# Weight-slot assignment in the runtime overflow branch of the expert layer

A Trainium2 kernel in Tile, reviewed for correctness before it was run.

## The reference

~~~python
import jax, jax.numpy as jnp
from jax import lax
import numpy as np
D_MODEL = 1024
BATCH = 1
SEQ = 512
DEPTH = 1
HEAD_DIM = 64
N_ATTN_HEADS = 8
ATTN_WIDTH = N_ATTN_HEADS * HEAD_DIM
N_SGU_GROUPS = 8
SGU_GROUP_DIM = 64
SGU_WIDTH = N_SGU_GROUPS * SGU_GROUP_DIM
MIX_WIDTH = ATTN_WIDTH + SGU_WIDTH
IN_WIDTH = 3 * ATTN_WIDTH + 2 * SGU_WIDTH
DILATION_PATTERNS = ((128, 1), (512, 4), (2048, 16))
SGU_CHUNK = 128
ROPE_THETA = 500000.0
ROT_DIM = HEAD_DIM // 4
N_GROUPS = 4
EXPERTS_PER_GROUP = 8
TOP_K = 2
EXPERT_FF = 256
LN_EPS = 1e-5
NEG_INF = -1e30
DEEPNORM_ALPHA = (2 * DEPTH) ** 0.25
DEEPNORM_BETA = (8 * DEPTH) ** -0.25
kernel_name = "hybrid_dilated_attn_sgu_hmoe_deepnorm"
def layer_norm(x, g, b):
    xf = x.astype(jnp.float32)
    mu = jnp.mean(xf, -1, keepdims=True)
    xc = xf - mu
    var = jnp.mean(xc * xc, -1, keepdims=True)
    return xc * lax.rsqrt(var + LN_EPS) * g.astype(jnp.float32) + b.astype(jnp.float32)
def rope_tables(positions):
    inv = ROPE_THETA ** (-jnp.arange(0, ROT_DIM, 2, dtype=jnp.float32) / ROT_DIM)
    ang = positions.astype(jnp.float32)[..., None] * inv
    return jnp.cos(ang)[:, :, None, :], jnp.sin(ang)[:, :, None, :]
def apply_partial_rope(t, cos, sin):
    half = ROT_DIM // 2
    t1, t2 = t[..., :half], t[..., half:ROT_DIM]
    return jnp.concatenate([t1 * cos - t2 * sin, t2 * cos + t1 * sin, t[..., ROT_DIM:]], -1)
def dilated_window_attention(q, k, v, window, dilation):
    B, S, H, Dh = q.shape
    d = dilation
    L = S // d
    w_sub = window // d
    blk = min(w_sub, L)
    nb = -(-L // blk)
    Lp = nb * blk
    def to_blocks(t):
        t = t.reshape(B, L, d, H, Dh)
        t = jnp.pad(t, ((0, 0), (0, Lp - L), (0, 0), (0, 0), (0, 0)))
        return t.reshape(B, nb, blk, d, H, Dh)
    qb, kb, vb = to_blocks(q), to_blocks(k), to_blocks(v)
    def with_prev(t):
        prev = jnp.pad(t, ((0, 0), (1, 0), (0, 0), (0, 0), (0, 0), (0, 0)))[:, :nb]
        return jnp.concatenate([prev, t], axis=2)
    kk, vv = with_prev(kb), with_prev(vb)
    s = jnp.einsum('bnqrhe,bnkrhe->bnrhqk', qb, kk) * (Dh ** -0.5)
    qi = jnp.arange(blk)[:, None]
    kj = jnp.arange(2 * blk)[None, :]
    dist = qi + blk - kj
    key_pos = jnp.arange(nb)[:, None, None] * blk - blk + kj[None]
    valid = (dist >= 0) & (dist <= w_sub) & (key_pos >= 0)
    valid = valid[None, :, None, None]
    s = jnp.where(valid, s, NEG_INF)
    m = jnp.max(s, -1)
    p = jnp.where(valid, jnp.exp(s - m[..., None]), 0.0)
    l = jnp.sum(p, -1)
    m_t = jnp.moveaxis(m, -1, 2)
    l_t = jnp.moveaxis(l, -1, 2)
    o = jnp.einsum('bnrhqk,bnkrhe->bnqrhe', p, vv) / l_t[..., None]
    o = o.reshape(B, Lp, d, H, Dh)[:, :L].reshape(B, S, H, Dh)
    m_t = m_t.reshape(B, Lp, d, H)[:, :L].reshape(B, S, H)
    l_t = l_t.reshape(B, Lp, d, H)[:, :L].reshape(B, S, H)
    return o, m_t, l_t
def dilated_mixture_attention(q, k, v):
    res = [dilated_window_attention(q, k, v, w, d) for (w, d) in DILATION_PATTERNS]
    m_all = jnp.stack([r[1] for r in res], 0)
    l_all = jnp.stack([r[2] for r in res], 0)
    o_all = jnp.stack([r[0] for r in res], 0)
    wts = l_all * jnp.exp(m_all - jnp.max(m_all, 0, keepdims=True))
    o = jnp.sum(wts[..., None] * o_all, 0) / jnp.sum(wts, 0)[..., None]
    B, S, H, Dh = q.shape
    return o.reshape(B, S, H * Dh)
def spatial_gating(u, vs, ln_g, ln_b, w_spatial, b_spatial):
    B, S, _ = u.shape
    u = jax.nn.gelu(u.astype(jnp.float32), approximate=False)
    vs = layer_norm(jax.nn.gelu(vs.astype(jnp.float32), approximate=False), ln_g, ln_b)
    vc = vs.reshape(B, S // SGU_CHUNK, SGU_CHUNK, N_SGU_GROUPS, SGU_GROUP_DIM)
    causal = jnp.tril(jnp.ones((SGU_CHUNK, SGU_CHUNK), jnp.float32))
    w = w_spatial.astype(jnp.float32) * causal
    z = jnp.einsum('gts,bcsge->bctge', w, vc)
    z = z + b_spatial.astype(jnp.float32).T[None, None, :, :, None]
    return u * z.reshape(B, S, SGU_WIDTH)
def hierarchical_moe(h, w_group, b_group, w_expert, b_expert, w_gate_up, w_down):
    B, S, D = h.shape
    t = h.reshape(B * S, D)
    g_logits = (t @ w_group + b_group).astype(jnp.float32)
    p_group = jax.nn.softmax(g_logits, -1)
    g_onehot = jax.nn.one_hot(jnp.argmax(g_logits, -1), N_GROUPS, dtype=jnp.float32)
    p_sel = jnp.sum(p_group * g_onehot, -1)
    e_logits = (jnp.einsum('td,gde->tge', t, w_expert) + b_expert).astype(jnp.float32)
    e_sel = jnp.einsum('tge,tg->te', e_logits, g_onehot)
    top_vals, top_idx = lax.top_k(e_sel, TOP_K)
    top_w = jax.nn.softmax(top_vals, -1)
    e_gate = jnp.einsum('tk,tke->te', top_w,
                        jax.nn.one_hot(top_idx, EXPERTS_PER_GROUP, dtype=jnp.float32))
    gate = g_onehot[:, :, None] * e_gate[:, None, :] * p_sel[:, None, None]
    y = jnp.zeros((B * S, D), jnp.float32)
    for g in range(N_GROUPS):
        gu = jnp.einsum('td,edf->tef', t, w_gate_up[g]).astype(jnp.float32)
        a, b = gu[..., :EXPERT_FF], gu[..., EXPERT_FF:]
        act = jax.nn.silu(a) * b * gate[:, g, :, None]
        y = y + jnp.einsum('tef,efd->td', act, w_down[g].astype(jnp.float32))
    return y.reshape(B, S, D)
def setup_inputs(seed: int = 0) -> dict:
    key = jax.random.key(seed)
    ks = jax.random.split(key, 18)
    f32 = jnp.float32
    x = jax.random.normal(ks[0], (BATCH, SEQ, D_MODEL), f32)
    positions = (jax.random.randint(ks[1], (BATCH, 1), 0, 4096, dtype=jnp.int32)
                 + jnp.arange(SEQ, dtype=jnp.int32)[None, :])
    col_scale = jnp.concatenate([jnp.ones((2 * ATTN_WIDTH,), f32),
                                 jnp.full((ATTN_WIDTH,), DEEPNORM_BETA, f32),
                                 jnp.ones((2 * SGU_WIDTH,), f32)])
    w_in = jax.random.normal(ks[2], (DEPTH, D_MODEL, IN_WIDTH), f32) * (D_MODEL ** -0.5) * col_scale
    sgu_ln_g = 1.0 + 0.1 * jax.random.normal(ks[3], (DEPTH, SGU_WIDTH), f32)
    sgu_ln_b = 0.02 * jax.random.normal(ks[4], (DEPTH, SGU_WIDTH), f32)
    w_spatial = jax.random.normal(ks[5], (DEPTH, N_SGU_GROUPS, SGU_CHUNK, SGU_CHUNK), f32) * (SGU_CHUNK ** -0.5)
    b_spatial = 1.0 + 0.1 * jax.random.normal(ks[6], (DEPTH, N_SGU_GROUPS, SGU_CHUNK), f32)
    w_out = jax.random.normal(ks[7], (DEPTH, MIX_WIDTH, D_MODEL), f32) * (MIX_WIDTH ** -0.5) * DEEPNORM_BETA
    ln1_g = 1.0 + 0.1 * jax.random.normal(ks[8], (DEPTH, D_MODEL), f32)
    ln1_b = 0.02 * jax.random.normal(ks[9], (DEPTH, D_MODEL), f32)
    w_group = jax.random.normal(ks[10], (DEPTH, D_MODEL, N_GROUPS), f32) * (D_MODEL ** -0.5)
    b_group = 0.01 * jax.random.normal(ks[11], (DEPTH, N_GROUPS), f32)
    w_expert = jax.random.normal(ks[12], (DEPTH, N_GROUPS, D_MODEL, EXPERTS_PER_GROUP), f32) * (D_MODEL ** -0.5)
    b_expert = 0.01 * jax.random.normal(ks[13], (DEPTH, N_GROUPS, EXPERTS_PER_GROUP), f32)
    w_gate_up = jax.random.normal(ks[14], (DEPTH, N_GROUPS, EXPERTS_PER_GROUP, D_MODEL, 2 * EXPERT_FF), f32) * (D_MODEL ** -0.5)
    w_down = jax.random.normal(ks[15], (DEPTH, N_GROUPS, EXPERTS_PER_GROUP, EXPERT_FF, D_MODEL), f32) * (EXPERT_FF ** -0.5) * DEEPNORM_BETA
    ln2_g = 1.0 + 0.1 * jax.random.normal(ks[16], (DEPTH, D_MODEL), f32)
    ln2_b = 0.02 * jax.random.normal(ks[17], (DEPTH, D_MODEL), f32)
    return {"x": x, "positions": positions, "w_in": w_in, "sgu_ln_g": sgu_ln_g,
            "sgu_ln_b": sgu_ln_b, "w_spatial": w_spatial, "b_spatial": b_spatial,
            "w_out": w_out, "ln1_g": ln1_g, "ln1_b": ln1_b, "w_group": w_group,
            "b_group": b_group, "w_expert": w_expert, "b_expert": b_expert,
            "w_gate_up": w_gate_up, "w_down": w_down, "ln2_g": ln2_g, "ln2_b": ln2_b}
def reference(x, positions, w_in, sgu_ln_g, sgu_ln_b, w_spatial, b_spatial, w_out,
              ln1_g, ln1_b, w_group, b_group, w_expert, b_expert, w_gate_up, w_down,
              ln2_g, ln2_b):
    B, S, _ = x.shape
    cos, sin = rope_tables(positions)
    h = x.astype(jnp.float32)
    for layer in range(DEPTH):
        proj = h @ w_in[layer]
        a0 = ATTN_WIDTH
        q = proj[..., 0:a0].reshape(B, S, N_ATTN_HEADS, HEAD_DIM).astype(jnp.float32)
        k = proj[..., a0:2 * a0].reshape(B, S, N_ATTN_HEADS, HEAD_DIM).astype(jnp.float32)
        v = proj[..., 2 * a0:3 * a0].reshape(B, S, N_ATTN_HEADS, HEAD_DIM).astype(jnp.float32)
        u = proj[..., 3 * a0:3 * a0 + SGU_WIDTH]
        vs = proj[..., 3 * a0 + SGU_WIDTH:]
        q = apply_partial_rope(q, cos, sin)
        k = apply_partial_rope(k, cos, sin)
        attn_out = dilated_mixture_attention(q, k, v)
        sgu_out = spatial_gating(u, vs, sgu_ln_g[layer], sgu_ln_b[layer],
                                 w_spatial[layer], b_spatial[layer])
        mix = jnp.concatenate([attn_out, sgu_out], -1) @ w_out[layer].astype(jnp.float32)
        h = layer_norm(DEEPNORM_ALPHA * h + mix, ln1_g[layer], ln1_b[layer])
        moe = hierarchical_moe(h, w_group[layer], b_group[layer], w_expert[layer],
                               b_expert[layer], w_gate_up[layer], w_down[layer])
        h = layer_norm(DEEPNORM_ALPHA * h + moe, ln2_g[layer], ln2_b[layer])
    return h.astype(x.dtype)
_drawn_inputs = setup_inputs
def setup_inputs(seed=0):
    import zlib
    import numpy as np
    out = dict(_drawn_inputs(seed))
    spreads = {}
    factors = {'sgu_ln_g': 2.899, 'sgu_ln_b': 8.0, 'b_group': 22.491, 'b_expert': 8.0, 'ln2_b': 2.896}
    for name, (base, spread) in spreads.items():
        noise = np.random.default_rng([zlib.crc32(name.encode()), seed]).standard_normal(out[name].shape)
        drawn = base * np.exp(spread * noise) if base else spread * noise
        out[name] = __import__('jax').numpy.asarray(drawn.astype(out[name].dtype))
    for name, factor in factors.items():
        out[name] = (out[name] * factor).astype(out[name].dtype)
    return out
~~~

## The kernel before

This version deadlocked:

~~~text
DeadlockException: Deadlock detected!
Tile wc0_4088 (needed by I-4076, BassTileLoopBlock from kernel.py::1089) is waiting for a slot of tag 'wc0' (without tag= or offset=, a tile's tag is its name) of pool 'w0' (bufs=1); all of that tag's slots are held by wc0_3919.
If the tiles on a line above must be live at the same time, raise bufs= for their tag or give some of them another tag.
  line 1147, in kernel: with tile.TileContext(nc) as tc:
~~~

Parts that the change does not touch are left out, as marked.

~~~python
import math
from contextlib import ExitStack
import numpy as np
import concourse.bass as bass
import concourse.tile as tile
from concourse import mybir
from concourse.masks import make_identity
F32 = mybir.dt.float32
F32R = mybir.dt.float32r
BF16 = mybir.dt.bfloat16
I32 = mybir.dt.int32
U32 = mybir.dt.uint32
AF = mybir.ActivationFunctionType
ALU = mybir.AluOpType
AX = mybir.AxisListType
PSUM = bass.MemoryType.PSUM
DRAM = bass.MemoryType.DRAM
S = 512
D = 1024
H = 8
HD = 64
NT = 4
KD = 8
NE = 32
CAP = 64
NPAIR = NE // 2
SUMMED = (0, 1, 2, NPAIR - 1)
FF = 256
ALPHA = 2.0 ** 0.25
EPS = 1e-5
THETA = 500000.0
ROT = 16
BIG = 1.0e30
def row_bc(ap, n, parts=128):
    return bass.AP(tensor=ap.tensor, offset=ap.offset, ap=[[0, parts], [1, n]])
def rsqrt_dve(nc, pool, y, var, n, name):
    v = pool.tile([128, n], F32, name=name + "_v")
    s = pool.tile([128, n], F32, name=name + "_s")
# ... lines 39 to 45 left out
def layer(tc, I, out):
# ... lines 47 to 50 left out
    wout_d = I["w_out"][0].rearrange("(k p) n -> p k n", p=128)
    wgu_d = I["w_gate_up"][0].rearrange("g e (p k) f -> (g e) p (k f)", p=128)
    wd_d = I["w_down"][0].rearrange("g e (p c) d -> (g e) p (c d)", p=128)
    out_d = out[0].rearrange("(i p) d -> p i d", p=128)
    stacks, late_p = {}, []
    def open_pool(name, side="left", space=None):
# ... lines 57 to 62 left out
        p = es.enter_context(tc.tile_pool(**kw))
# ... lines 64 to 78 left out
    def ps_acc():
        return ps_pj.tile([128, 512], F32, name="acc", bufs=4)
    def ps_t():
        return ps_tp.tile([128, 4, 128], F32, name="tp", bufs=2)
    def ps_s():
        return ps_sc.tile([128, 512], F32, name="sc", bufs=2)
    def bc(t, shape):
        return t.to_broadcast(shape)
    h_dram = dram.tile([S, D], F32, name="h_dram")
    y_dram = dram.tile([2 * S, D], F32, name="y_dram")
    y_v = y_dram.rearrange("(z i p) d -> p i z d", p=128, z=2)
    zeros = const.tile([128, 256], F32, name="zeros")
    x_sb = const.tile([128, NT, D], F32, name="x_sb")
    ident = const.tile([128, 128], F32, name="ident")
    mT = [mixp.tile([128, 2, KD, 128], F32R, name=f"mT{i}") for i in range(NT)]
    BLK = [0, 512, 2048, 1536, 1024]
    raws = {}
    last_w = [None]
    def load_w(b, k, n=2):
        raw = pj.tile([128, 2, 512], F32, name="w_raw", bufs=4)
# ... lines 99 to 116 left out
    xTh = pj.tile([128, KD, S], F32R, name="xTh")
    xTl = pj.tile([128, KD, S], F32R, name="xTl")
# ... lines 119 to 129 left out
    cos2 = sgp.tile([128, NT, 2, 8], F32, name="cos2")
    sin2 = sgp.tile([128, NT, 2, 8], F32, name="sin2")
    MAG = 1.5 * 2.0 ** 23
    def rope_tables():
        pos_i = sgp.tile([4, 128], I32, name="pos_i")
        pool_e.dma_start(out=pos_i, in_=I["positions"].rearrange("a (i p) -> (a i) p", p=128))
        pos_f = sgp.tile([4, 128], F32, name="pos_f")
# ... lines 137 to 139 left out
        pos = sgp.tile([128, NT], F32, name="pos")
        dve.tensor_copy(pos, tp[:, 0, 0:4])
        inv = np.float32(THETA) ** (-np.arange(0, ROT, 2, dtype=np.float32) / np.float32(ROT))
        invt = sgp.tile([128, 8], F32, name="invt")
        for j in range(8):
            pool_e.memset(invt[:, j:j + 1], float(inv[j]))
        def tl(name, *shape):
            return sgp.tile([128, *shape], F32, name=name)
        ang, nrd, nhi, nlo, red = (tl(n, NT, 8) for n in ("ang", "nrd", "nhi", "nlo", "red"))
        dve.tensor_tensor(ang, bc(pos[:, :, None], [128, NT, 8]), bc(invt[:, None, :], [128, NT, 8]), op=ALU.mult)
        TWO_PI = 2.0 * math.pi
# ... lines 151 to 171 left out
        PI_LO = float(np.nextafter(np.float32(math.pi), np.float32(0)))
# ... lines 173 to 183 left out
    abias = seq.tile([128, 4, 128], F32, name="abias")
    def attention_bias():
        def tl(name):
            return sgp.tile([128, 128], F32, name=name)
# ... lines 188 to 208 left out
    sg_g = sgp.tile([128, 512], F32, name="sg_g")
    sg_b = sgp.tile([128, 512], F32, name="sg_b")
    wsT = sgp.tile([128, 8, 128], F32, name="wsT")
    bsp = sgp.tile([128, 8], F32, name="bsp")
    bsp8 = sgp.tile([8, 128], F32, name="bsp8")
    ws = sgp.tile([128, 8, 128], F32, name="ws")
# ... lines 215 to 230 left out
    kh = seq.tile([128, 2, 4, S], F32R, name="kh")
    kl = seq.tile([128, 2, 4, S], F32R, name="kl")
    half = [slice(0, 64), slice(64, 128)]
    v_sb = seq.tile([128, NT, 512], F32, name="v_sb")
    vs_sb = sgp.tile([128, NT, 512], F32, name="vs_sb")
    u_sb = sgp.tile([128, NT, 512], F32, name="u_sb")
# ... lines 237 to 239 left out
    def proj_block(b, evac, first=None):
        acc = [ps_acc() for _ in range(NT)]
        ws_ = {}
        def w(k):
            if k not in ws_:
# ... lines 245 to 247 left out
                wh = pj.tile([128, 512], F32R, name="w_hi", bufs=6)
                wl = pj.tile([128, 512], F32R, name="w_lo", bufs=6)
# ... lines 250 to 284 left out
    def rope_evac(parts, nb):
        def f(i, acc):
            t = pj.tile([128, H, HD], F32, name="qk_nat", bufs=4)
# ... lines 288 to 290 left out
            a = pj.tile([128, H, 2, 8], F32, name="rope_a", bufs=2)
            b = pj.tile([128, H, 2, 8], F32, name="rope_b", bufs=2)
# ... lines 293 to 303 left out
    mv = sgp.tile([128, NT, 2], F32, name="mv")
    def vs_evac(i, acc):
        act.activation(vs_sb[:, i], acc, AF.Gelu)
        st = sgp.tile([128, 6], F32, name="st", bufs=2)
        dve.bn_stats(st, vs_sb[:, i])
        dve.bn_aggr(mv[:, i], st)
    def sgu_norm():
        rs = sgp.tile([128, NT], F32, name="rs")
        var4 = sgp.tile([128, NT], F32, name="var4")
# ... lines 313 to 317 left out
    def sgu_z(gg):
        zp = ps_tp.tile([128, 2, NT, 64], F32, name="tp", bufs=2)
# ... lines 320 to 334 left out
    def softmax(h, i, sc):
# ... lines 336 to 340 left out
        st4 = seq.tile([128, 4], F32, name="st4", bufs=8)
        P = (seq if i < NT - 1 else late_p[0]).tile([128, n], F32, name=f"P{i}", bufs=2)
# ... lines 343 to 349 left out
    LOOK = 5
    EARLY = 5
# ... lines 352 to 416 left out
    NSLOT = 20
    slots = [None] * NSLOT
    wq = []
    def wslots(a, b, side):
        p = open_pool(f"w{a}", side=side)
        for z in range(a, b):
            slots[z] = lambda z=z: p.tile([128, 2048], F32, name=f"wc{z}")
        return p
    def wslots_in(p, z, tag):
        slots[z] = lambda: p.tile([128, 2048], F32, name=f"wc{z}", tag=tag)
    w0 = wslots(0, 6, "right")
    wo_raw = w0.tile([128, 4, 512], F32, name="wo_raw")
    wslots_in(w0, 11, "wo_raw")
    ln1_g = w0.tile([128, D], F32, name="ln1_g")
# ... lines 431 to 443 left out
    for p in range(NPAIR):
        gu = [wgu_d[2 * p + z][:, c * 2048:(c + 1) * 2048] for c in range(2) for z in range(2)]
        dn = [wd_d[2 * p + z] for z in range(2)]
        srcs += gu + dn
    opA = open_pool("opA", side="right")
    KORD = [4, 5, 6, 7, 0, 1, 2, 3]
    wo = [opA.tile([128, 4, 512], F32R, name=f"wo{z}") for z in range(4)]
# ... lines 451 to 480 left out
    wr = ep.tile([128, KD, 40], F32, name="wr")
# ... lines 482 to 501 left out
    def finish_unit(z):
        h, i = units[z]
        hp, par = h // 2, h % 2
        if hp not in PTs:
            PTs[hp] = aw.tile([128, 20, 128], F32, name="PT", bufs=2)
        tp = ps_t()
        P = Ps.pop(z)
# ... lines 509 to 522 left out
    FZ = (6, 7, 9, 11, 13, 18, 20, 23, 28, 29, 31, 31)
    WZ = (1, 3, 5, 8, 14, 18, 27, 29)
# ... lines 525 to 542 left out
    ln1_b = w7.tile([128, D], F32, name="ln1_b")
    slots[19] = lambda: [p.tile([128, D], F32, name=f"wc19{n[-1]}", tag=n) for p, n in ((w0, "ln1_g"), (w7, "ln1_b"))]
    op = open_pool("op")
    early = op.tile([128, 784], F32, name="early", tag="S0")
# ... lines 547 to 549 left out
    gbT = op.tile([128, 2, 8], F32, name="gbT")
    lg = op.tile([128, NT, 40], F32, name="lg")
    lb = op.tile([128, 40], F32, name="lb")
    eps = op.tile([128, 1], F32, name="eps")
    pool_e.memset(eps, EPS)
    csum = op.tile([128, 40], F32, name="csum")
# ... lines 556 to 574 left out
    st1 = op.tile([128, NT, 2, 6], F32, name="st1")
# ... lines 576 to 580 left out
    def r_transpose(i, n):
        rTs[i, n] = op.tile([128, 4, 128], F32, name="rT", bufs=2)
# ... lines 583 to 593 left out
    def ln1_stats(i):
        mv1 = op.tile([128, 6], F32, name="mv1", bufs=4)
# ... lines 596 to 624 left out
    def iota(name, shape, pattern, base=0, cm=0, dt=F32, keep=False):
        t = (keep_p if keep else op).tile(shape, dt, name=name)
# ... lines 627 to 635 left out
    ones = op.tile([128, 128], BF16, name="ones")
    tri = op.tile([128, 128], BF16, name="tri")
    pool_e.memset(ones, 1.0)
    pool_e.affine_select(out=tri, in_=ones, pattern=[[1, 128]], compare_op=ALU.is_gt, fill=0.0, base=0, channel_multiplier=-1)
    vals = keep_p.tile([128, NT, 2, 7], BF16, name="vals")
# ... lines 641 to 645 left out
    def small(name, *shape, dt=F32, keep=False):
        return (keep_p if keep else op).tile([128, *shape], dt, name=name)
# ... lines 648 to 652 left out
    A = small("A", NT, 2, NE, dt=BF16)
# ... lines 654 to 706 left out
    def route_spill():
        Ag = op.tile([128, NT, 2, NE], F32, name="Ag", tag="S0")
# ... lines 709 to 721 left out
    def pair_sel(p, a, b):
        if p >= NPAIR:
            return
        if p not in sels:
            sels[p] = (op.tile([128, 8, 128], BF16, name=f"sel{p}") if p < 3 else
                       keep_p.tile([128, 8, 128], BF16, name="sel", bufs=1))
# ... lines 728 to 733 left out
    def pair_out(p, ip):
        if p not in SUMMED:
            tos[p] = keep_p.tile([128, 1], I32, name="to", bufs=6)
            dve.scalar_tensor_tensor(tos[p], ip[:, 6:7], float(1 << 20), tgs[p][:, 0:1], op0=ALU.add, op1=ALU.add)
    def pair_tok(p, ip, n):
        tgs[p] = keep_p.tile([128, 2], F32, name="tg", bufs=6)
        tis[p] = keep_p.tile([128, 1], I32, name="ti", bufs=6)
# ... lines 741 to 745 left out
    def gather(p):
        pool_e.indirect_dma_start(out=xgs[p % 2], out_offset=None, in_=h_dram[:, :],
                                  in_offset=bass.IndirectOffsetOnAxis(ap=tis[p][:, 0:1], axis=0),
                                  bounds_check=S - 1, oob_is_err=False)
    def gate_up(p, xT, k, gp):
# ... lines 751 to 756 left out
    def slots_of(i):
        pair_sel(0, i, i + 1)
        if not S0:
            t = op.tile([128, NT, 128], F32, name="S0")
# ... lines 761 to 787 left out
    L = NT - 1
# ... lines 789 to 835 left out
    xg12 = opA.tile([128, 2, D], F32, name="xg12", tag="wo3")
# ... lines 837 to 841 left out
    xT0 = [op.tile([128, 4, 128], F32, name="rT", bufs=2) for _ in range(2)]
# ... lines 843 to 893 left out
            for p in range(3):
                dve.tensor_reduce(tgs[p][:, 1:2], ips[p][:, 3:6], axis=AX.X, op=ALU.add)
                pair_out(p, ips[p])
    gspill = emask
    close_pool("op")
    close_pool("ep")
    mo = open_pool("mo")
    wk = open_pool("wk")
    xTm = [wk.tile([128, 2, 4, 128], F32, name="xTm", bufs=2) for _ in range(2)]
    def one_hot(p):
        G = wk.tile([128, S], F32R, name="G", bufs=1)
        for i in range(NT):
            pool_e.tensor_scalar(G[:, i * 128:i * 128 + 128], iota_t, 128.0 * i, tgs[p][:, 0:1], op0=ALU.add, op1=ALU.is_equal)
        return G
    def transposed(xg, xT, kk):
        xv = xg.rearrange("s (q k) -> s k q", k=KD)
        tp = ps_t()
        for j in range(4):
            pe.transpose(out=tp[:, j], in_=xv[:, kk * 4 + j], identity=ident)
        (act.copy if kk else dve.tensor_copy)(xT[:, kk], tp)
    def gated(gp, gates):
        sa = mo.tile([128, FF], F32, name="sa", bufs=1)
        act.activation(sa, gp[:, 0:FF], AF.Silu)
        dve.scalar_tensor_tensor(sa, sa, gates, gp[:, FF:], op0=ALU.mult, op1=ALU.mult)
        return sa
    def act_transposed(sa):
        av = sa.rearrange("s (q c) -> s c q", c=2)
        tp = ps_s().rearrange("p (c s) -> p c s", c=4)
        for c in range(2):
            pe.transpose(out=tp[:, c], in_=av[:, c], identity=ident)
        aT = mo.tile([128, 2, 128], F32, name="aT", bufs=1)
        act.copy(aT, tp[:, 0:2])
        return aT
    def down(p, aT, dp=None):
        dp = dp or [ps_acc() for _ in range(2)]
        last = p == NPAIR - 1
        y = [wk.tile([128, D], F32R, name="y", bufs=2) for _ in range(2 if p in SUMMED else 1)]
        for n in range(2):
            ns = slice(n * 512, n * 512 + 512)
            for c in range(2):
                for z in range(2):
                    zs = slice(64 * z, 64 * z + 64)
                    w = wq[6 * p + 4 + z]
                    pe.matmul(dp[n][zs], aT[:, c, zs], w[c][:, ns], start=(c == 0), stop=(c == 1))
            if p not in SUMMED:
                (dve.tensor_copy if n else act.copy)(y[0][:, ns].bitcast(F32), dp[n])
            elif not last:
                act.activation(y[0][:, ns], dp[n], AF.Copy)
                dve.tensor_tensor(y[1][:, ns], dp[n], y[0][:, ns].bitcast(F32), op=ALU.subtract)
            else:
                act.activation(y[0][:, ns], dp[n], AF.Copy, accum_out=rs[:, 2 * n:2 * n + 1])
                dve.scalar_tensor_tensor(y[1][:, ns], dp[n], 1.0, y[0][:, ns].bitcast(F32), op0=ALU.mult, op1=ALU.subtract,
                                         accum_out=rs[:, 2 * n + 1:2 * n + 2])
        if p not in SUMMED:
            pool_e.indirect_dma_start(out=y_dram[:, :], out_offset=bass.IndirectOffsetOnAxis(ap=tos[p][:, 0:1], axis=0),
                                      in_=y[0].bitcast(F32), in_offset=None, bounds_check=2 * S - 1, oob_is_err=False)
        wfill(min(6 * p + 6 + NSLOT, len(srcs) - 2))
        return y
    def combine(G, y, i, n):
        cb = ps_s()
        g = G[:, i * 128:(i + 1) * 128]
        ns = slice(n * 512, n * 512 + 512)
        pe.matmul(cb, g, y[0][:, ns], start=True, stop=False)
        pe.matmul(cb, g, y[1][:, ns], start=False, stop=True)
        dve.tensor_tensor(x_sb[:, i, ns], x_sb[:, i, ns], cb, op=ALU.add)
    def fetch(p):
        if p < NPAIR:
            ip = ps_s()
            pair_list(p, ip, 0, 7)
            pair_tok(p, ip, 2)
            pair_out(p, ip)
            gather(p)
    def read_back():
        rb = []
        for i in range(NT):
            t = slots[(len(srcs) + i) % NSLOT]()
            t = t if isinstance(t, list) else [t[:, z * D:z * D + D] for z in range(2)]
            for z in range(2):
                sp.dma_start(out=t[z], in_=y_v[:, i, z])
            rb.append(t)
        ts = []
        for z in range(2):
            t = slots[len(wq) % NSLOT]()
            wq.append([t[:, c * D:c * D + D] for c in range(2)])
            ts.append(t.rearrange("p (c n d) -> p n c d", c=2, n=2))
        for n in range(2):
            for z in range(2):
                sp.dma_start(out=ts[z][:, n], in_=srcs[len(srcs) - 2 + z].rearrange("p (c n d) -> p n c d", c=2, n=2)[:, n])
        return rb
    tiles = [(i, n) for i in range(NT) for n in range(2)]
    for kk in range(2):
        transposed(xgs[1], xTm[1], kk)
    wfill(4 + NSLOT)
    sa = gated(gp, tgs[0][:, 1:2])
    fetch(3)
    for p in range(1, NPAIR):
        gp = ps_acc()
        left = []
        for k in range(KD):
            gate_up(p, [xTm[p % 2][:, kk] for kk in range(2)], k, gp)
            if k == 0:
                pair_sel(p + 3, 0, NT)
            if k == 1:
                if p - 1 in SUMMED:
                    G = one_hot(p - 1)
                aT = act_transposed(sa)
            if k == 3:
                y = down(p - 1, aT)
                if p - 1 in SUMMED:
                    left = list(tiles)
            if k in (4, 5) and p + 1 < NPAIR:
                transposed(xgs[(p + 1) % 2], xTm[(p + 1) % 2], k - 4)
            if k == 5:
                fetch(p + 3)
            if k in (5, 6):
                for z in range(3):
                    if left:
                        combine(G, y, *left.pop(0))
        wfill(min(6 * p + 4 + NSLOT, len(srcs) - 2))
        sa = gated(gp, tgs[p][:, 1:2])
        for t in left:
            combine(G, y, *t)
    rb = read_back()
    ln2 = slots[0]().rearrange("p (a d) -> p a d", a=2)
    ln2_g, ln2_b = ln2[:, 0], ln2[:, 1]
    sp.dma_start(out=ln2_g, in_=row_bc(I["ln2_g"], D))
    sp.dma_start(out=ln2_b, in_=row_bc(I["ln2_b"], D))
    G = one_hot(NPAIR - 1)
    aT = act_transposed(sa)
    o2 = [slots[z]().rearrange("p (a d) -> p a d", a=2) for z in (1, 2)]
    o_sb = [o2[i // 2][:, i % 2] for i in range(NT)]
    sq = slots[3]().rearrange("p (a d) -> p a d", a=4)
    eps2 = mo.tile([128, 1], F32, name="eps2")
    pool_e.memset(eps2, EPS / ALPHA ** 2)
    act.preload_act_table(AF.Sqrt)
    st2 = mo.tile([128, NT, 8], F32, name="st2")
    rs = mo.tile([128, 4], F32, name="rs")
    ra = mo.tile([128, NT], F32, name="ra")
    nm = mo.tile([128, NT], F32, name="nm")
    dp = [ps_acc() for _ in range(2)]
    fin = {}
    def fin_start(i, n):
        if n == 0 or (i, n) not in fin:
            fin[i, n] = (ps_acc, ps_s, ps_t, ps_acc)[i]()
            if i == 2:
                fin[i, n] = fin[i, n].rearrange("p a b -> p (a b)")
        pe.matmul(fin[i, n], ident, x_sb[:, i, n * 512:n * 512 + 512], start=True, stop=False)
    def fin_add(i, n):
        for z in range(2):
            pe.matmul(fin[i, n], G[:, i * 128:i * 128 + 128], y[z][:, n * 512:n * 512 + 512], start=False, stop=(z == 1))
    for i in range(NT):
        dve.tensor_tensor(x_sb[:, i], x_sb[:, i], rb[i][0], op=ALU.add)
        dve.scalar_tensor_tensor(x_sb[:, i], x_sb[:, i], 1.0, rb[i][1], op0=ALU.mult, op1=ALU.add, accum_out=ra[:, i:i + 1])
        if i < NT - 1:
            for n in range(2):
                fin_start(i, n)
    dve.tensor_scalar(ra, ra, -1.0 / D, None, op0=ALU.mult)
    y = down(NPAIR - 1, aT, dp)
    for i in range(NT - 1):
        fin_add(i, 0)
    fin_start(NT - 1, 0)
    mb = ps_acc()
    fin[NT - 1, 1] = mb
    for i in range(NT):
        pe.matmul(mb[:, 4 * i:4 * i + 4], G[:, i * 128:i * 128 + 128].bitcast(F32), rs, start=True, stop=True)
    dve.tensor_reduce(nm, mb[:, 0:4 * NT].rearrange("p (i a) -> p i a", a=4), axis=AX.X, op=ALU.add)
    dve.scalar_tensor_tensor(nm, nm, -1.0 / D, ra, op0=ALU.mult, op1=ALU.add)
    for i in range(NT - 1):
        fin_add(i, 1)
    fin_add(NT - 1, 0)
    fin_start(NT - 1, 1)
    fin_add(NT - 1, 1)
    for i in range(NT):
        t = st2[:, i]
        for n in range(2):
            act.activation(sq[:, 2 * (i % 2) + n], fin[i, n], AF.Square, bias=nm[:, i:i + 1], accum_out=t[:, n:n + 1])
        act.activation(t[:, 2:3], t[:, 0:1], AF.Identity, bias=eps2, scale=1.0 / D)
        act.activation(t[:, 3:4], t[:, 1:2], AF.Sqrt, bias=t[:, 2:3], scale=1.0 / D)
        hs = [slice(0, 512), slice(512, D)]
        for n in range(2):
            dve.scalar_tensor_tensor(o_sb[i][:, hs[n]], fin[i, n], nm[:, i:i + 1], ln2_g[:, hs[n]], op0=ALU.add, op1=ALU.mult)
        dve.reciprocal(t[:, 4:5], t[:, 3:4])
        for n in range(2):
            o = o_sb[i][:, hs[n]]
            dve.scalar_tensor_tensor(o, o, t[:, 4:5], ln2_b[:, hs[n]], op0=ALU.mult, op1=ALU.add)
            sp.dma_start(out=out_d[:, i, hs[n]], in_=o)
    seg.__exit__(None, None, None)
    full = nc.values_load(cmax_i[0:1, 0:1], min_val=0, max_val=S)
    ctr = small("ctr", 1, keep=True)
    pool_e.memset(ctr, 0.0)
    order.__exit__(None, None, None)
    with tc.If(full > CAP):
        for i in range(NT):
            for n in range(2):
                dve.tensor_copy(x_sb[:, i, n * 512:n * 512 + 512], fin[i, n])
        with tc.For_i(0, NE, 1) as e:
            def wload(z, src):
                t = slots[z]()
                sp.dma_start(out=t, in_=src.rearrange("a p f -> p (a f)"))
                return t
            og = [wload(c, wgu_d[bass.ds(e, 1), :, c * 2048:(c + 1) * 2048]) for c in range(2)]
            od = wload(2, wd_d[bass.ds(e, 1)])
            em = mo.tile([128, NE], F32, name="em")
            dve.tensor_scalar(em, iota_n, ctr, None, op0=ALU.is_equal)
            eg = mo.tile([128, NT, NE], F32, name="eg", tag="aT")
            dve.tensor_tensor(eg, gspill, bc(em[:, None, :], [128, NT, NE]), op=ALU.mult)
            og_t = mo.tile([128, NT], F32, name="og_t")
            dve.tensor_reduce(og_t, eg, axis=AX.X, op=ALU.add)
            dve.tensor_scalar(ctr, ctr, 1.0, None, op0=ALU.add)
            for i in range(NT):
                ho = xgs[i % 2]
                sp.dma_start(out=ho, in_=h_dram[i * 128:(i + 1) * 128, :])
                xT = [xTm[0][:, kk] for kk in range(2)]
                for kk in range(2):
                    transposed(ho, xTm[0], kk)
                gp = ps_acc()
                for k in range(KD):
                    pe.matmul(gp, xT[k // 4][:, k % 4], og[k // 4][:, (k % 4) * 512:(k % 4) * 512 + 512],
                              start=(k == 0), stop=(k == KD - 1))
                aT = act_transposed(gated(gp, og_t[:, i:i + 1]))
                dp = [ps_acc() for _ in range(2)]
                for n in range(2):
                    for c in range(2):
                        pe.matmul(dp[n], aT[:, c], od[:, c * 1024 + n * 512:c * 1024 + n * 512 + 512],
                                  start=(c == 0), stop=(c == 1))
                for n in range(2):
                    ys = x_sb[:, i, n * 512:(n + 1) * 512]
                    dve.tensor_tensor(ys, ys, dp[n], op=ALU.add)
        for i in range(NT):
            t = st2[:, i]
            o = o_sb[i]
            dve.tensor_reduce(t[:, 0:1], x_sb[:, i], axis=AX.X, op=ALU.add)
            dve.tensor_scalar(t[:, 2:3], t[:, 0:1], -1.0 / D, None, op0=ALU.mult)
            act.activation(o, x_sb[:, i], AF.Square, bias=t[:, 2:3], accum_out=t[:, 3:4])
            act.activation(t[:, 4:5], t[:, 3:4], AF.Sqrt, bias=eps2, scale=1.0 / D)
            dve.reciprocal(t[:, 5:6], t[:, 4:5])
            dve.scalar_tensor_tensor(o, x_sb[:, i], t[:, 2:3], ln2_g, op0=ALU.add, op1=ALU.mult)
            dve.scalar_tensor_tensor(o, o, t[:, 5:6], ln2_b, op0=ALU.mult, op1=ALU.add)
            sp.dma_start(out=out_d[:, i], in_=o)
    for n in list(stacks)[::-1]:
        close_pool(n)
_INS = ["x", "positions", "w_in", "sgu_ln_g", "sgu_ln_b", "w_spatial", "b_spatial", "w_out", "ln1_g", "ln1_b",
        "w_group", "b_group", "w_expert", "b_expert", "w_gate_up", "w_down", "ln2_g", "ln2_b"]
def kernel(**inputs):
    import concourse.bacc as _bacc
    from concourse.bass_utils import run_bass_kernel_spmd as _run
    nc = _bacc.Bacc("TRN2", target_bir_lowering=False, num_devices=1, dynamic_dma_scratch_size=8192)
    arrays, I = {}, {}
    for name in _INS:
        a = np.ascontiguousarray(inputs[name])
        arrays[f"in_{name}"] = a
        I[name] = nc.dram_tensor(f"in_{name}", a.shape, mybir.dt.from_np(a.dtype), kind="ExternalInput").ap()
    o = nc.dram_tensor("out_h", (1, S, D), F32, kind="ExternalOutput").ap()
    with tile.TileContext(nc) as tc:
        layer(tc, I, o)
    r = _run(nc, [arrays], core_ids=[0])
    return r.results[0]["out_h"]
~~~

## The change

The overflow branch recomputes every expert for spilled tokens inside a runtime loop, and it borrows three of the twenty weight-ring slots for that expert's gate/up and down matrices. The change has it borrow slots 4, 5 and 6 instead of 0, 1 and 2. By then slots 0 to 2 hold the second norm's parameters and the output tiles, which are used again after the loop. The main path is left as it was.

~~~diff
--- before.py
+++ after.py
@@ -1090,10 +1090,10 @@
             def wload(z, src):
                 t = slots[z]()
                 sp.dma_start(out=t, in_=src.rearrange("a p f -> p (a f)"))
                 return t
-            og = [wload(c, wgu_d[bass.ds(e, 1), :, c * 2048:(c + 1) * 2048]) for c in range(2)]
-            od = wload(2, wd_d[bass.ds(e, 1)])
+            og = [wload(4 + c, wgu_d[bass.ds(e, 1), :, c * 2048:(c + 1) * 2048]) for c in range(2)]
+            od = wload(6, wd_d[bass.ds(e, 1)])
             em = mo.tile([128, NE], F32, name="em")
             dve.tensor_scalar(em, iota_n, ctr, None, op0=ALU.is_equal)
             eg = mo.tile([128, NT, NE], F32, name="eg", tag="aT")
             dve.tensor_tensor(eg, gspill, bc(em[:, None, :], [128, NT, NE]), op=ALU.mult)
~~~

## The check

The check is the build for the chip, then a run in the instruction-level simulator with its race detector on. The run must end, and the outputs must be finite and agree with the reference within bounds. The ways it can end:

A. it passes
B. a data race: two accesses to the same memory (SBUF, PSUM or DRAM) that nothing orders, a PSUM bank conflict among them
C. a semaphore race: a wait that different increments can meet, or an increment or clear that is not ordered with a wait and can change what the wait sees
D. deadlock or hang: instructions wait on each other for ever, whether the build finds the cycle, the simulator stops, or the run times out
E. NaN or inf turns up in an output or on the way
F. wrong values: finite, but they differ from the reference by more than the check allows
G. a read of memory that was never written or still holds another tile's data, or an access out of bounds
H. the build refuses the kernel: no space, an operand or instruction that the hardware rules do not allow, or a check of the builder such as low-precision accumulation
I. the chip stops the program with an error

## The review, before the run

**Who owns slots 0 to 3.** `ln2 = slots[0]()` is read by `dve.scalar_tensor_tensor(o, x_sb[:, i], t[:, 2:3], ln2_g, ...)` after the loop, so `wc0` cannot be released before it. `o2` takes slots 1 and 2, and these are written and stored again after the loop. `sq` takes slot 3. The old loop asked for 0, 1 and 2, all of them live across it. The report named only `wc0`, but `wc1` and `wc2` were equally blocked. Moving all three requests is the right scope.

**Who owns slots 4 to 6.** Each pair adds six entries to `srcs` and `down` indexes `wq[6 * p + 4 + z]`, so there are 96 entries.
- The capped fill stops at 94. `read_back` takes `(96 + i) % 20` = 16 to 19 for the returned rows, then 94 and 95 map to 14 and 15.
- Pair 15 uses entries 90 to 95, which are slots 10 to 15.
- Slots 4, 5 and 6 last held entries 84, 85 and 86, which are gate/up pieces of pair 14 (84 to 87).
- Their last readers are the `gate_up(14, ...)` matmuls, well before the branch. Nothing later in the tail calls `slots[4..6]`.

With one buffer per tag, the three loop tiles therefore find free slots, and they are released at the end of each trip.

**Shapes.** Ordinary slots are `[128, 2048]`; only slot 19 returns a list. `og` slices 2048 columns and `od` is 2 x 1024 columns, so both still fit. Slot 6 comes from a pool other than `w0`, but it served entry 86 and stays open until the final `close_pool` loop.

**Other tags in the loop.** `eg` shares tag `aT`, and its only reader is the reduce into `og_t` before the first `act_transposed`. `sa` and `aT` are used one after another. `xTm[0]` and `xgs` are existing tiles whose main-path readers are finished. `em` and `og_t` are small and have their own tags.

**PSUM: the place that deserves the least trust.** At the branch, `fin` fills the scarce tags:
- four `acc` banks (`fin[0,*]`, `fin[3,0]`, `mb`);
- two `sc` banks (`fin[1,*]`);
- two `tp` banks (`fin[2,*]`).

The loop needs all three tags. The last `fin` readers are the eight `dve.tensor_copy(x_sb[...], fin[i, n])` inside the branch but before the loop. If a tile created outside can be released after its last read inside the branch, the loop proceeds. If it is held until the branch ends, the loop deadlocks again, this time on PSUM. The earlier report does not decide this, because `wc0` is the first tile the loop writes. It does show that scheduling reached the loop block inside the branch, so the branch is entered. The program order has no cycle: copy, release, loop.

**Main-path tail.** `dp` plus `fin[0,*]` make exactly four `acc` tiles. `fin_start(3, 0)` and `mb` follow the evacuation of `dp`. The PSUM page of the Trainium skill says that a starting matmul clears written bits, not data. The four closed single-matmul groups in `mb` therefore keep their values, and the restart of `mb` as `fin[3,1]` comes after `nm` has read it.

**Numerics.** `nm` combines `ra` with the gathered row sums, both scaled by -1/D. `eps2 = EPS / ALPHA ** 2` is consistent with a sum held divided by alpha. The residual `y[1]` restores precision lost in the F32R rounding. The scatter offset construction is partly hidden; it leaves a small risk of wrong or unwritten rows.

**Races.** Loads, copies and slot reuse are all on tracked tiles. The new slots add no untracked access.

The slot arithmetic closes the reported cycle. The remaining doubt is the release of `fin` inside the branch, and the copies are placed so that it can happen before the loop.

A 0.59, B 0.03, C 0.01, D 0.25, E 0.02, F 0.05, G 0.02, H 0.02, I 0.01

Forecast: A

## The result

The version deadlocked.

~~~text
DeadlockException: Deadlock detected!
Tile tp_4102 (needed by I-4076, BassTileLoopBlock from kernel.py::1089) is waiting for a slot of tag 'tp' (without tag= or offset=, a tile's tag is its name) of pool 'ps_tp' (bufs=2); all of that tag's slots are held by tp_3958, tp_3960.
If the tiles on a line above must be live at the same time, raise bufs= for their tag or give some of them another tag.
  line 1147, in kernel: with tile.TileContext(nc) as tc:
~~~

## The repair

A later version passed the same check. Against the failing version:

~~~diff
--- before.py
+++ after.py
@@ -1079,19 +1079,19 @@
             sp.dma_start(out=out_d[:, i, hs[n]], in_=o)
     seg.__exit__(None, None, None)
     full = nc.values_load(cmax_i[0:1, 0:1], min_val=0, max_val=S)
     ctr = small("ctr", 1, keep=True)
     pool_e.memset(ctr, 0.0)
     order.__exit__(None, None, None)
     with tc.If(full > CAP):
         for i in range(NT):
             for n in range(2):
-                dve.tensor_copy(x_sb[:, i, n * 512:n * 512 + 512], fin[i, n])
+                combine(G, y, i, n)
         with tc.For_i(0, NE, 1) as e:
             def wload(z, src):
                 t = slots[z]()
                 sp.dma_start(out=t, in_=src.rearrange("a p f -> p (a f)"))
                 return t
             og = [wload(4 + c, wgu_d[bass.ds(e, 1), :, c * 2048:(c + 1) * 2048]) for c in range(2)]
             od = wload(6, wd_d[bass.ds(e, 1)])
             em = mo.tile([128, NE], F32, name="em")
             dve.tensor_scalar(em, iota_n, ctr, None, op0=ALU.is_equal)
~~~

## Why

The fault is a PSUM tag that stays full while a block inside the overflow branch asks for it.

**The holder, first in code order.** In the tail, `fin_start(i, n)` picks its tile with `(ps_acc, ps_s, ps_t, ps_acc)[i]()`. For `i == 2` it calls `ps_t()` twice, once for each `n`, because `(2, 1)` is not yet in `fin`. That fills tag `tp`, whose `ps_t` has `bufs=2`. The message lists exactly two holders, `tp_3958` and `tp_3960`, which fits these two tiles. Their last reads come later, inside `with tc.If(full > CAP)`: `dve.tensor_copy(x_sb[:, i, n * 512:n * 512 + 512], fin[i, n])`.

**The waiter, later in code order.** In the same branch, `tc.For_i(0, NE, 1)` calls `transposed(ho, xTm[0], kk)`, which does `tp = ps_t()`. This is the loop's first PSUM request. The message names the loop block of line 1089, I-4076, as needing a third `tp`.

**The cycle.** The loop waits for the release of a `fin[2, n]` slot. A release depends on all accessors of the tile, and one accessor is a copy inside the `If`. An `If` is scheduled as one discrete unit. The run fits a release that can come only after that whole unit, and the unit contains the loop. So the loop waits for the end of a block it is part of. The copies standing before the loop in the text do not help.

**The other tags are just as full.** `fin[1, 0]` and `fin[1, 1]` take both `sc` slots. `fin[0, 0]`, `fin[0, 1]`, `fin[3, 0]` and `mb` take all four `acc` slots. The loop needs those tags too, in `act_transposed` and in `gp` and `dp`. The tool reports only `tp`. Raising `bufs=` has no room: four `acc`, two `tp` and two `sc` tiles, each 2 KiB per partition, are the eight PSUM banks.

**What the reviewed change did.** It cured the earlier wait on `wc0`, since the report no longer names it. The copies of `fin` were already there before the change, but the loop asks for `wc0` earlier than for `tp`, so that wait was reported first.

**The repair.** One line changes: the copy becomes `combine(G, y, i, n)`. No access to `fin` remains inside the branch. The last readers are now the `Square` activations and the `scalar_tensor_tensor` calls of the tail, so all eight slots can be released before the `If`. `combine` computes the same sum again: `x_sb` plus the products of `G` with `y[0]` and `y[1]`, which is what `fin` held. It takes its `cb` from `ps_s()` inside the branch. Since that version passes, `sc` tiles made inside the branch are evidently given back before the loop. `G` and `y` are now outside tiles read in the branch, but the loop asks for neither tag.

This is a cure, paid for with 16 matmuls in the branch. The lines with slots 4, 5 and 6 are kept in it, so they are not at fault. Hoisting the eight copies above the `If` should also free the slots, but it would overwrite `x_sb` on the main path at extra cost (not run).

**Not settled.** The release rule for an outside tile read inside an `If` is inferred from the failing and passing builds and the description of `If`; no scheduler code is shown. Nor is it shown whether the simulated inputs take the branch.

## On a chip

The build stops while it allocates slots, so no program exists that a chip could run. A hand-ordered program that copies the banks out and then reuses them would have no such wait, so the objection is to the block structure given to the scheduler. This rests on the tool message and the code; nothing shown tests it on a chip.

## The review in hindsight

The review found the exact place and counted it correctly: four `acc`, two `sc` and two `tp` banks held by `fin`, all three tags needed by the loop. It even wrote the failing case: "If it is held until the branch ends, the loop deadlocks again, this time on PSUM." It then gave D 0.25 and chose A.

The step that went wrong is "The program order has no cycle: copy, release, loop." It assumed that the copies inside the branch could trigger a release there, as they would in straight-line code. The closing sentence leans on the same assumption: "the copies are placed so that it can happen before the loop."

The code gave grounds for doubt. The `fin` tiles are made before `with tc.If(full > CAP)` and read inside it. An `If` is scheduled as one unit, and a release waits for all accessors. With no spare slot in any of the three tags, the verdict hung on that single untested release, so it could not count as closed.

It was right that the earlier report did not decide the matter, and right that slots 4 to 6 are free; the passing version keeps them.

## What to carry to other kernels

For every tile written before a conditional block and read or written inside it, count its slot as taken until the block ends, and compare that count with what the code inside the block, loops included, requests from the same tag. Where too few slots are spare for those requests, move every access to such a tile ahead of the block, recompute the value there from operands whose tags the block does not request, or let the block request tags that have enough free slots, as the loop here does with slots 4, 5 and 6. A deadlock report may name one full tag while others are full too, so after fixing it recount every tag the waiting block needs.
